# A change to a kernel

A Trainium2 kernel in Tile. Each change is traced through the code before it is run; then its result is given, and at the end why.

## The inputs

From the reference program:

~~~python
D_MODEL = 1024
BATCH = 1
SEQ = 1024
DEPTH = 1
GRID_W = 64
D_MIX = D_MODEL
D_CONV = D_MIX // 2
D_ATTN = D_MIX - D_CONV
HEAD_DIM = 64
N_HEADS = D_ATTN // HEAD_DIM
CONV_WIDTH = 31
NA_ROWS = 8
NA_COLS = 16
D_FF = -(-8 * D_MODEL // (3 * 256)) * 256
D_IN = 2 * D_CONV + 3 * D_ATTN
EPS = 1e-6
kernel_name = "hybrid_conformer_conv_neighbourhood_attn_block"
_drawn_inputs = setup_inputs
def setup_inputs(seed: int = 0) -> dict:
    key = jax.random.key(seed)
    ks = jax.random.split(key, 16)
    f32 = jnp.float32
    n = lambda k, shape, s: (jax.random.normal(k, shape, f32) * s).astype(f32)
    return {
        "x": n(ks[0], (BATCH, SEQ, D_MODEL), 1.0),
        "norm1_g": 1.0 + n(ks[1], (DEPTH, D_MODEL), 0.02),
        "w_in": n(ks[2], (DEPTH, D_MODEL, D_IN), D_MODEL ** -0.5),
        "q_norm_g": 1.0 + n(ks[3], (DEPTH, HEAD_DIM), 0.02),
        "k_norm_g": 1.0 + n(ks[4], (DEPTH, HEAD_DIM), 0.02),
        "rpb": n(ks[5], (DEPTH, N_HEADS, 2 * NA_ROWS - 1, 2 * NA_COLS - 1), 0.1),
        "dw_kernel": n(ks[6], (DEPTH, CONV_WIDTH, D_CONV), CONV_WIDTH ** -0.5),
        "dw_bias": n(ks[7], (DEPTH, D_CONV), 0.02),
        "conv_ln_g": 1.0 + n(ks[8], (DEPTH, D_CONV), 0.02),
        "conv_ln_b": n(ks[9], (DEPTH, D_CONV), 0.02),
        "w_out": n(ks[10], (DEPTH, D_MIX, D_MODEL), D_MIX ** -0.5),
        "norm2_g": 1.0 + n(ks[11], (DEPTH, D_MODEL), 0.02),
        "w_gate": n(ks[12], (DEPTH, D_MODEL, D_FF), D_MODEL ** -0.5),
        "w_up": n(ks[13], (DEPTH, D_MODEL, D_FF), D_MODEL ** -0.5),
        "w_down": n(ks[14], (DEPTH, D_FF, D_MODEL), D_FF ** -0.5),
    }
def setup_inputs(seed=0):
    import zlib
    import numpy as np
    out = dict(_drawn_inputs(seed))
    spreads = {}
    factors = {'norm1_g': 5.151,
     'q_norm_g': 8.0,
     'k_norm_g': 8.0,
     'rpb': 5.783,
     'dw_bias': 11.391,
     'conv_ln_g': 19.796,
     'conv_ln_b': 19.197,
     'norm2_g': 4.093}
    for name, (base, spread) in spreads.items():
        noise = np.random.default_rng([zlib.crc32(name.encode()), seed]).standard_normal(out[name].shape)
        drawn = base * np.exp(spread * noise) if base else spread * noise
        out[name] = __import__('jax').numpy.asarray(drawn.astype(out[name].dtype))
    for name, factor in factors.items():
        out[name] = (out[name] * factor).astype(out[name].dtype)
    return out
~~~

## The kernel

This version passes the check below. Parts that the changes do not touch are left out, as marked.

~~~python
import numpy as np
import concourse.bass as bass
import concourse.tile as tile
from concourse import bacc, bass_utils, mybir
F32 = mybir.dt.float32
F32R = mybir.dt.float32r
AF = mybir.ActivationFunctionType
OP = mybir.AluOpType
PSUM = bass.MemoryType.PSUM
P = 128
D = 1024
S = 1024
KB = D // P
DC = 512
NH = 8
HD = 64
CW = 31
FF = 2816
FB = FF // P
EPS = 1e-6
NEG = -1e30
GW = 64
AR = 12
SIDE = (16, 17, 18, 19, 20, 21, 22)
WIN = ((0, 24, 8), (8, 32, 0), (24, 32, 0), (40, 24, 0))
def layout(v):
    f = {k: np.asarray(a)[0] for k, a in v.items()}
    w_in = f["w_in"]
    ag = w_in[:, :2 * DC].reshape(KB, P, 8, P).transpose(2, 1, 0, 3)
    qkv = w_in[:, 2 * DC:].reshape(4, 2, P, 3, 512).transpose(3, 0, 2, 1, 4)
    gu = np.stack([f["w_gate"], f["w_up"]]).reshape(2, KB, P, FB, P).transpose(3, 0, 2, 1, 4)
    wd = f["w_down"].reshape(FB, P, D)
    par = np.concatenate([
        f["norm1_g"].reshape(KB, P).T,
        f["dw_kernel"].reshape(CW, 4, P).transpose(2, 1, 0).reshape(P, 4 * CW),
        f["dw_bias"].reshape(4, P).T,
        f["conv_ln_g"].reshape(4, P).T,
        f["conv_ln_b"].reshape(4, P).T,
        np.concatenate([f["q_norm_g"]] * 2)[:, None],
        np.concatenate([f["k_norm_g"]] * 2)[:, None],
        f["norm2_g"].reshape(KB, P).T,
    ], axis=1)
    xt = f["x"].T.reshape(4, 2, P, 2, 512).transpose(3, 0, 2, 1, 4)
    out = {
        "x": f["x"],
        "xp": f["x"].reshape(2, 8, 4, 16, D).transpose(4, 0, 2, 3, 1).reshape(KB, P, S),
        "xt": xt,
        "xa": np.concatenate([xt[0, 0, :, 0, :256], f["norm1_g"][:2 * P].reshape(2, P).T], axis=1),
        "ag": ag.reshape(8, P, KB * P),
        "qkv": qkv.reshape(3, 4, P, 1024),
        "wo": f["w_out"],
        "gu": gu.reshape(FB, 2, P, KB * P),
        "wd": wd,
        "rpb": f["rpb"],
        "par": par,
    }
    return {k: np.ascontiguousarray(a) for k, a in out.items()}
def body(tc, a):
    from contextlib import ExitStack
    with ExitStack() as ctx:
        build(ctx, tc, a)
def build(ctx, tc, a):
    nc = tc.nc
    pe, act, dve, pool = nc.tensor, nc.scalar, nc.vector, nc.gpsimd
    sb = ctx.enter_context(tc.tile_pool(name="sb", bufs=1))
    ps = ctx.enter_context(tc.tile_pool(name="ps", bufs=1, space=PSUM))
    ctx.enter_context(tc.manual_schedule())
    dr = ctx.enter_context(tc.tile_pool(name="dr", bufs=1, space=bass.MemoryType.DRAM))
    def T(tag, shape, bufs, name, dt=F32):
        return sb.tile(shape, dt, tag=tag, bufs=bufs, name=name)
    def G(name, dt=F32):
        return T("G", [P, 1024], 21, name, dt)
    def R(name):
        return T("R", [P, 1024], 4, name)
    def H(name, dt=F32):
        return T("H", [P, 4096], 7, name, dt)
    def ST(name, dt=F32):
        return T("st", [P, 512], 5, name, dt)
    def SM(name, n=8):
        return T("sm", [P, 8], 12, name)[:, :n]
    def mm(name):
        return ps.tile([P, 512], F32, tag="mm", bufs=4, name=name)
    def tp(name):
        return ps.tile([P, 512], F32, tag="tp", bufs=2, name=name)
    def cv(name):
        return ps.tile([P, 1024], F32, tag="cv", bufs=1, name=name)
    def split(hi, lo, src, sub=(pool,)):
        act.copy(hi, src)
        n = src.shape[-1] // len(sub)
        for i, eng in enumerate(sub):
            sl = slice(i * n, (i + 1) * n)
            eng.tensor_tensor(*[w[..., sl] for w in (lo, src, hi.bitcast(F32))], OP.subtract)
    def mac(acc, l, r, start, stop):
        (lh, ll), (rh, rl) = l, r
        pe.matmul(acc, lh, rh, start=start, stop=False, skip_group_check=True)
        pe.matmul(acc, lh, rl, start=False, stop=False, skip_group_check=True)
        pe.matmul(acc, ll, rh, start=False, stop=stop, skip_group_check=True)
    def lr(w):
        return w[:, :512], w[:, 512:]
    woven = []
    def weave():
        if woven:
            woven.pop(0)()
    def unravel():
        while woven:
            weave()
    chunks, raws = [], {}
    pos = [0, 0]
    def want(src, name, dst, sub=(pool,)):
        chunks.append((src, name, dst, sub))
    def issue():
        if pos[0] < len(chunks):
            src, name, _, _ = chunks[pos[0]]
            if pos[0] not in raws:
                raws[pos[0]] = R(name + "r")
            d = raws[pos[0]]
            if len(src.shape) == 3:
                d = d.rearrange("p (k m) -> p k m", k=src.shape[1])
            sl = slice(512 if name == "wk0" else 0, None)
            nc.sync.dma_start(d[:, sl], src[:, sl])
            pos[0] += 1
    def take(n=1, ahead=True):
        for _ in range(n):
            i = pos[1]
            while pos[0] <= i:
                issue()
            _, _, dst, sub = chunks[i]
            hi, lo = dst()
            split(hi, lo, raws.pop(i), sub)
            pos[1] += 1
            if ahead and pos[0] < i + 4:
                issue()
    def take_parts(jobs, n=4, sub=pool):
        i = pos[1]
        hi, lo = chunks[i][2]()
        w = 1024 // n
        def part(o):
            sl = slice(o, o + w)
            split(hi[:, sl], lo[:, sl], raws[i][:, sl], (sub,))
            if o + w == 1024:
                raws.pop(i)
                issue()
        pos[1] += 1
        jobs.extend(lambda o=o: part(o) for o in range(0, 1024, w))
    def g_pair(name, into):
        def dst():
            hl = (G(name + "h", F32R), G(name + "l", F32R))
            into.append(hl)
            return hl
        return dst
    def quad(name, into):
        held, n = [], [0]
        def dst():
            if not held:
                held.append(H(name, F32R))
            o = n[0] * 2048
            n[0] += 1
            hl = (held[0][:, o:o + 1024], held[0][:, o + 1024:o + 2048])
            into.append(hl)
            return hl
        return dst
# ... lines 162 to 164 left out
    for k2 in range(4):
        want(a["qkv"][1, k2], f"wk{k2}", wkq if k2 < 2 else g_pair(f"wk{k2}", wn[1]), (dve, pool))
    for c in range(4):
        for i in (1, 0):
# ... lines 169 to 173 left out
    def wo_dst(d, k0):
        def dst():
            if (d, k0 // 4) == (1, 1):
                if not woq:
                    woq.append(H(f"wo{d}{k0}", F32R))
                o = k0 % 4 * 1024
                hl = (woq[0][:, o:o + 1024], woq[0][:, o + 1024:o + 2048])
            else:
                hl = (G(f"wo{d}{k0}h", F32R), G(f"wo{d}{k0}l", F32R))
            for j in range(2):
                wo[d, k0 + j] = [w[:, j * 512:(j + 1) * 512] for w in hl]
            return hl
        return dst
    for d in range(2):
        for k0 in (4, 6, 0, 2):
            want(a["wo"][k0 * P:(k0 + 2) * P, d * 512:(d + 1) * 512].rearrange("(k p) m -> p k m", p=P),
                 f"wo{d}{k0}", wo_dst(d, k0), (pool,) * 4 if d == 0 and k0 < 4 else (dve,) if d == 1 else (pool,))
    hT = [[H(f"hT{h}{w}", F32R).rearrange("p (k s) -> p k s", s=512) for w in range(2)] for h in range(2)]
    x_t, xr = {}, {}
    FIRST, SECOND, ALL = slice(0, 256), slice(256, 512), slice(0, 512)
    def load_x(t):
        x_t[t] = G(f"x{t}")
        nc.sync.dma_start(x_t[t], a["x"][t * P:(t + 1) * P, :])
    def load_xt(h, kp, sl):
        if (h, kp) not in xr:
            xr[h, kp] = G(f"xt{h}{kp}").rearrange("p (k s) -> p k s", s=512)
        ks = slice(1, 2) if (h, kp, sl) == (0, 0, FIRST) else slice(0, 2)
        nc.sync.dma_start(xr[h, kp][:, ks, sl], a["xt"][h, kp][:, ks, sl])
    xr[0, 0] = G("xt00").rearrange("p (k s) -> p k s", s=512)
    raws[0] = R("wk0r")
    ones = ST("ones")[:, :P]
    ident = T("ident", [P, P], 1, "ident")
    par = T("par", [P, 154], 1, "par")
    one = T("one", [P, 1], 1, "one")
    xa = ST("xa")[:, :258]
    nc.sync.dma_start(xa, a["xa"])
    nc.scalar.dma_start(raws[0][:, :512], chunks[0][0][:, :512])
    nc.scalar.dma_start(par, a["par"])
    for kp in range(4):
        load_xt(0, kp, FIRST)
        if kp < 3:
            issue()
        load_xt(0, kp, SECOND)
    g1 = par[:, 0:8]
    dwk = par[:, 8:132].rearrange("p (c t) -> p c t", t=CW)
    dwb, lng, lnb = par[:, 132:136], par[:, 136:140], par[:, 140:144]
    qg, kg, g2 = par[:, 144:145], par[:, 145:146], par[:, 146:154]
    eps = T("eps", [P, 1], 1, "eps")
    dve.memset(eps, EPS)
    dve.memset(one, 1.0)
    warm = SM("warm", 1)
    act.activation(warm, eps, AF.Sqrt)
    pool.memset(ones, 1.0)
    run_up = tp("up")
    for _ in range(9):
        pe.matmul(run_up[:, :P], ones, ones, start=True, stop=True)
    pool.affine_select(ident, ones, pattern=[[-1, P]], compare_op=OP.is_equal, fill=0.0,
                       base=0, channel_multiplier=1)
    qgs = T("qgs", [P, 1], 1, "qgs")
    t1 = [dr.tile([NH, 16, 15, ncol], F32, name=f"t1{ty}") for ty, ncol in enumerate((24, 32, 24))]
    tf = {(rh, ty): dr.tile([16, 8, NH, AR * t1[ty].shape[-1]], F32, name=f"tf{rh}{ty}")
          for rh in range(2) for ty in range(3)}
    def rstd_of(ss, scale, name):
        n = ss.shape[-1]
        sd = SM(name + "d", n)
        act.activation(sd, ss, AF.Sqrt, bias=eps, scale=scale)
        r = SM(name + "r", n)
        dve.reciprocal(r, sd)
        return r
    r1 = T("r1", [P, 8], 1, "r1")
    def h_split(h, k, sl):
        src, g = xr[h, k // 2][:, k % 2, sl], g1[:, k:k + 1]
        if (h, sl) == (0, FIRST) and k < 2:
            g = xa[:, 256 + k:257 + k]
            if k == 0:
                src = xa[:, :256]
        hi, lo = [w[:, k, sl] for w in hT[h]]
        act.activation(hi, src, AF.Copy, scale=g)
        dve.scalar_tensor_tensor(lo, src, g, hi.bitcast(F32), OP.mult, OP.subtract)
    def bn_sum(t, ss=None):
        st, mv = T("bn", [P, 2, 6], 2, f"sb{t}"), SM(f"sv{t}", 2)
        ss = SM(f"s1{t}", 1) if ss is None else ss
        for i in range(2):
            dve.bn_stats(st[:, i], x_t[t][:, i * 512:(i + 1) * 512])
        dve.bn_aggr(mv, st)
        dve.scalar_tensor_tensor(ss, mv[:, 0:1], mv[:, 0:1], mv[:, 1:2], OP.mult, OP.add)
        return ss, 1.0
    def sq_sum(t, ss=None):
        ss = SM(f"s1{t}", 1) if ss is None else ss
        act.activation(cv(f"j{t}"), x_t[t], AF.Square, accum_out=ss)
        return ss, 1.0 / D
    def stats1(t):
        root1(t, *(bn_sum if t % 2 else sq_sum)(t))
    def root1(t, ss, scale):
        n = ss.shape[-1]
        sd = SM(f"sd1{t}", n)
        act.activation(sd, ss, AF.Sqrt, bias=eps, scale=scale)
        dve.reciprocal(r1[:, t:t + n], sd)
    rb = []
    def r_rows(h):
        if not rb:
            rb.append(G("rb"))
        pt = tp(f"rb{h}")
        for i in range(4):
            pe.transpose(pt[:, i * P:(i + 1) * P], r1[:, 4 * h + i:4 * h + i + 1].to_broadcast([P, P]), ident)
        dve.tensor_copy(rb[0][:, h * 512:(h + 1) * 512], pt)
    def nat(n, t, bank=mm):
        z = bank(f"z{n}{t}")
        h, o = divmod(t * P, 512)
        for k in range(KB):
            mac(z, [q[:, k, o:o + P] for q in hT[h]],
                [q[:, (k % 2) * 512:(k % 2) * 512 + 512] for q in wn[n][k // 2]], k == 0, k == KB - 1)
            weave()
        return z
    u = []
    def span(t):
        lo, hi = max(0, 15 - t), min(S, S + 15 - t)
        return slice(lo, hi), slice(lo + t - 15, hi + t - 15)
    def conv_taps():
        for c in range(4):
            while len(u) <= c or not u[c][1]:
                yield False
            uc = u[c][0]
            acc = cv(f"cv{c}")
            dve.tensor_scalar(acc, uc, dwk[:, c, 15:16], dwb[:, c:c + 1], op0=OP.mult, op1=OP.add)
            yield True
            for t in range(CW):
                if t != 15 and t not in SIDE:
                    o, i = span(t)
                    dve.scalar_tensor_tensor(acc[:, o], uc[:, i], dwk[:, c, t:t + 1], acc[:, o], OP.mult, OP.add)
                    yield True
            for _ in range(2 * len(SIDE)):
                if len(aside) <= c or not aside[c][1]:
                    side()
            dve.tensor_tensor(uc, acc, aside[c][0], OP.add)
            yield True
    aside = []
    def side_taps():
        for c in range(4):
            while len(u) <= c or not u[c][1]:
                yield
            uc = u[c][0]
            pa = G(f"pa{c}")
            aside.append([pa, False])
            for n, t in enumerate(SIDE):
                o, i = span(t)
                if n == 0:
                    pool.memset(pa[:, S - 1:], 0.0)
                    act.activation(pa[:, o], uc[:, i], AF.Copy, scale=dwk[:, c, t:t + 1])
                else:
                    pr = G(f"pr{c}{t}")
                    act.activation(pr[:, o], uc[:, i], AF.Copy, scale=dwk[:, c, t:t + 1])
                    pool.tensor_tensor(pa[:, o], pa[:, o], pr[:, o], OP.add)
                aside[c][1] = n == len(SIDE) - 1
                yield
    sides = side_taps()
    def side():
        next(sides, None)
    conv = conv_taps()
    def pump(n):
        for _ in range(n):
            if not next(conv, False):
                return
    qT, kT = H("qT").rearrange("p (c s) -> p c s", s=S), H("kT").rearrange("p (c s) -> p c s", s=S)
    def head_sq(n, t, z):
        sq, ss = ST(f"sq{n}{t}"), SM(f"s{n}{t}")
        r = r1[:, t:t + 1]
        if n == 1 and t < 4:
            act.activation(sq, z, AF.Square, scale=r)
            dve.tensor_reduce(ss, sq.rearrange("p (h d) -> p h d", d=HD), mybir.AxisListType.X, OP.add)
        else:
            for h in range(NH):
                act.activation(sq[:, h * HD:(h + 1) * HD], z[:, h * HD:(h + 1) * HD], AF.Square, scale=r,
                               accum_out=ss[:, h:h + 1])
        sd = SM(f"d{n}{t}")
        act.activation(sd, ss, AF.Sqrt, bias=eps, scale=1.0 / HD)
        return sd
    def head_scale(n, t, z, sd):
        r = SM(f"r{n}{t}")
        dve.reciprocal(r, sd)
        zn = ST(f"zn{n}{t}")
        dve.scalar_tensor_tensor(zn.rearrange("p (h d) -> p h d", d=HD), z.rearrange("p (h d) -> p h d", d=HD),
                                 r1[:, t:t + 1], r[:, :, None].to_broadcast([P, NH, HD]), OP.mult, OP.mult)
        return zn
    def head_T(n, t, zn):
        pt = tp(f"zt{n}{t}")
        for c in range(4):
            pe.transpose(pt[:, c * P:(c + 1) * P], zn[:, c * P:(c + 1) * P], ident)
        if n == 0:
            q5 = qT.rearrange("p c (h b j i) -> p c h b j i", h=2, b=4, j=16)
            p5 = pt.rearrange("p (c i b j) -> p c i b j", c=4, i=2, j=16)
            for i in range(2):
                act.activation(q5[:, :, t // 4, :, :, 2 * (t % 4) + i], p5[:, :, i], AF.Copy, scale=qgs)
        else:
            act.activation(kT[:, :, t * P:(t + 1) * P], pt.rearrange("p (c s) -> p c s", s=P), AF.Copy, scale=kg)
    vd = dr.tile([S, 512], F32, name="vd")
    def value_out(t, z):
        vs = ST(f"vs{t}")
        act.activation(vs, z, AF.Copy, scale=r1[:, t:t + 1])
        nc.scalar.dma_start(vd[t * P:(t + 1) * P, :], vs)
    pend = []
    def step(post=None, n_taps=4):
        todo = pend[:]
        pend.clear()
        if post is not None:
            pend.append(post)
        behind()
        for f in todo:
            f(n_taps)
        if not todo:
            pump(n_taps)
        side()
    def head_post(n, t, z, lag=7):
        def f(n_taps):
            sd = head_sq(n, t, z)
            pump(2 + {(1, 5): 3, (0, 1): 2}.get((n, t), 0))
            zn = head_scale(n, t, z, sd)
            pump(1)
            woven.extend([lambda: None] * lag)
            woven.append(lambda: head_T(n, t, zn))
        return f
    def glu_step(c, h, part, accs, extra=None):
        acc = accs[part] = mm(f"gl{c}{h}{part}")
        w = [q.rearrange("p (k m) -> p k m", m=P) for q in wag[1 - part, c][0]]
        for k in range(KB):
            mac(acc, [q[:, k, :] for q in w], [q[:, k, :] for q in hT[h]], k == 0, k == KB - 1)
            weave()
        if extra:
            extra(0)
        def gate(n_taps):
            sg = accs["sg"] = ST(f"sg{c}{h}")
            row = rb[0][:, h * 512:(h + 1) * 512]
            dve.tensor_tensor(sg, acc, row, OP.mult)
            act.activation(sg, sg, AF.Sigmoid)
            pump(2 if (c, h) == (1, 0) else 1)
            dve.tensor_tensor(sg, sg, row, OP.mult)
            pump(n_taps - 2)
        def val(n_taps):
            if h == 0:
                u.append([G(f"u{c}"), False])
            dve.tensor_tensor(u[c][0][:, h * 512:(h + 1) * 512], acc, accs["sg"], OP.mult)
            u[c][1] = h == 1
            pump(3)
        step((gate, val)[part])
    aside_dma = []
    def bias_tables():
        neg = G("neg")
        pool.memset(neg, NEG)
        def fill1(ty):
            n = 15 * t1[ty].shape[-1]
            nc.sync.dma_start(t1[ty].rearrange("h j u b -> (h j) (u b)"), neg[:, :n])
        def fill2(rh, ty):
            n = 3 * AR * t1[ty].shape[-1] if ty != 1 else 2 * AR * 32
            for o in range(0, NH * AR * t1[ty].shape[-1], n):
                w = min(n, NH * AR * t1[ty].shape[-1] - o)
                nc.sync.dma_start(tf[rh, ty].rearrange("j i h c -> (j i) (h c)")[:, o:o + w], neg[:, :w])
        def run(ty, j):
            b0, shift = ((max(j - 8, 0), 15), (j, 7), (min(j, 8), 7))[ty]
            o = b0 - j + shift
            nc.sync.dma_start(t1[ty][:, j, :, b0:b0 + 16], a["rpb"][:, :, o:o + 16])
        def rows_of(rh, ty, i):
            ncol = t1[ty].shape[-1]
            a0 = max(i - 4, 0) if rh == 0 else min(i, 4)
            u0 = a0 - i + (7 if rh == 0 else 3)
            nc.sync.dma_start(tf[rh, ty][:, i, :, a0 * ncol:(a0 + 8) * ncol],
                              t1[ty][:, :, u0:u0 + 8, :].rearrange("h j u b -> j h (u b)"))
        for ty in (0, 2, 1):
            fill1(ty)
        for ty in (0, 2, 1):
            aside_dma.extend(lambda ty=ty, j=j: run(ty, j) for j in range(16))
            for rh in range(2):
                aside_dma.append(lambda rh=rh, ty=ty: fill2(rh, ty))
        for ty in (0, 2, 1):
            for rh in range(2):
                aside_dma.extend(lambda rh=rh, ty=ty, i=i: rows_of(rh, ty, i) for i in range(8))
    def behind(n=6):
        for _ in range(n):
            if aside_dma:
                aside_dma.pop(0)()
    def project(n, t, post):
        z = nat(n, t)
        step(post(n, t, z))
    zs = [mm(f"z1{t}") for t in range(4)]
    def four(kp, js, ts):
        for j, t in ((j, t) for j in js for t in ts):
            k = 2 * kp + j
            mac(zs[t], [q[:, k, t * P:(t + 1) * P] for q in hT[0]],
                [q[:, j * 512:(j + 1) * 512] for q in wn[1][kp]], k == 0, k == KB - 1)
    def first_two(j):
        for part in range(2):
            for t in range(2):
                hi, lo = [q[:, j, t * P:(t + 1) * P] for q in hT[0]]
                wh, wl = [q[:, j * 512:(j + 1) * 512] for q in wn[1][0]]
                if part == 0:
                    pe.matmul(zs[t], hi, wh, start=j == 0, stop=False, skip_group_check=True)
                    pe.matmul(zs[t], lo, wh, start=False, stop=False, skip_group_check=True)
                else:
                    pe.matmul(zs[t], hi, wl, start=False, stop=False, skip_group_check=True)
    for kp in range(4):
        parts = []
        take_parts(parts, 2, dve)
        for j in range(2):
            h_split(0, 2 * kp + j, FIRST)
            parts[j]()
        for j in range(2):
            h_split(0, 2 * kp + j, SECOND)
# ... lines 480 to 485 left out
        if kp < 3:
            if kp > 0:
                four(kp, (0, 1), (0, 1))
            four(kp, (0, 1), (2, 3))
    dve.tensor_scalar(qgs, qg, HD ** -0.5, None, op0=OP.mult)
    take(1, False)
    ss = SM("s123", 2)
# ... lines 493 to 510 left out
    glu_step(0, 0, 0, accs)
    for k in range(4, KB):
        h_split(1, k, ALL)
    ss = SM("s14", 4)
    for t in range(4, 8):
        bn_sum(t, ss[:, t - 4:t - 3])
    act.activation(ss, ss, AF.Sqrt, bias=eps)
    dve.reciprocal(r1[:, 4:], ss)
    glu_step(0, 0, 1, accs)
    accs = {}
    glu_step(0, 1, 0, accs)
    glu_step(0, 1, 1, accs, lambda _: r_rows(1))
    for t in range(4, 8):
        project(1, t, head_post)
        if t in (4, 6):
            take()
        if t == 4:
            bias_tables()
    for c in range(1, 4):
        for h in range(2):
            accs = {}
            for part in range(2):
                glu_step(c, h, part, accs)
                if c < 3 and part == 0 or c == 3 and (h, part) != (1, 1):
                    take(2 if c == 3 and h == part == 0 else 1)
    for t in range(8):
        project(0, t, head_post)
        if t % 2 == 0:
            take()
    def table(rh, ty):
        n = AR * t1[ty].shape[-1]
        src = tf[rh, ty].rearrange("j i h c -> (j i) (h c)")
        if rh == 0 and ty == 0:
            parts = [(G(f"tab{k}")[:, :n * min(3, NH - 3 * k)], 3 * k) for k in range(3)]
        else:
            parts = [(H(f"tab{rh}{ty}")[:, :NH * n], 0)]
        heads = []
        for w, h0 in parts:
            nc.sync.dma_start(w, src[:, h0 * n:h0 * n + w.shape[-1]])
            heads += [w[:, o:o + n] for o in range(0, w.shape[-1], n)]
        return heads
    vwt, vw = {}, {}
    def load_vw(cb, *gs):
        c0, ncol, _ = WIN[cb]
        if gs[0] % 2 == 0:
            vwt[cb, gs[0] // 2] = G(f"vw{cb}{gs[0]}").rearrange("p (g d) -> p g d", d=512)
        w = vwt[cb, gs[0] // 2]
        for r in range(4):
            nc.sync.dma_start(w[r * ncol:(r + 1) * ncol, gs[0] % 2:gs[-1] % 2 + 1, :],
                              vd.rearrange("(g r c) d -> r c g d", r=4, c=GW)[r, c0:c0 + ncol, gs[0]:gs[-1] + 1, :])
        for g in gs:
            vw[cb, g] = w[:4 * ncol, g % 2, :]
    k4 = kT.rearrange("p c (r w) -> p c r w", w=GW)
    order = [(rh, cb) for cb in (0, 3, 1, 2) for rh in range(2)]
    tab, et, es, pTs, os_, sums, pp, mx, cvs = {}, {}, {}, {}, {}, {}, {}, {}, {}
    at = []
    def score_mm(i):
        s_, hp = divmod(i, 4)
        rh, cb = order[s_]
        t = rh * 4 + cb
        c0, ncol, _ = WIN[cb]
        s2 = cv(f"s{i}") if i > 0 and i % 2 == 0 else None
        out = []
        for hh in range(2):
            s = (mm(f"s{i}{hh}") if s2 is None else lr(s2)[hh])[:, :AR * ncol]
            pe.matmul(s, qT[hh * HD:(hh + 1) * HD, hp, t * P:(t + 1) * P],
                      k4[hh * HD:(hh + 1) * HD, hp, rh * 4:rh * 4 + AR, c0:c0 + ncol], start=True, stop=True)
            out.append(s)
        return out
    def score_max(i, hh, s):
        s_, hp = divmod(i, 4)
        rh, cb = order[s_]
        if i not in es:
            et[i] = G(f"e{i}").rearrange("p (h n) -> p h n", h=2)
            es[i] = et[i][:, :, :AR * WIN[cb][1]]
            sums[i] = SM(f"rs{i}", 2)
        mx[i, hh] = SM(f"mx{i}{hh}", 1)
        dve.tensor_tensor_reduce(out=es[i][:, hh], in0=s[hh], in1=tab[rh, cb][2 * hp + hh], scale=-1.0,
                                 scalar=3.0e38, op0=OP.add, op1=OP.min, accum_out=mx[i, hh])
    def score_exp(i, hh):
        e = es[i][:, hh]
        act.activation(e, e, AF.Exp, bias=mx.pop((i, hh)), scale=-1.0, accum_out=sums[i][:, hh:hh + 1])
    def both(i, s):
        for hh in range(2):
            score_max(i, hh, s)
            score_exp(i, hh)
    def score_norm(i):
        rs = sums.pop(i)
        dve.reciprocal(rs, rs)
        for hh in range(2):
            pool.tensor_scalar(es[i][:, hh], es[i][:, hh], rs[:, hh:hh + 1], 1.0, op0=OP.mult, op1=OP.mult)
    def flip(i):
        s_, hp = divmod(i, 4)
        m = 4 * WIN[order[s_][1]][1]
        if i % 2 == 0:
            cvs[i] = cv(f"p{i}")
        pp[i] = lr(cvs[i]) if i % 2 == 0 else [mm(f"p{i}{hh}") for hh in range(2)]
        for hh, pt in enumerate(pp[i]):
            for g in range(3):
                pe.transpose(pt[:m, g * P:(g + 1) * P], es[i][:, hh, g * m:(g + 1) * m], ident)
    def flip_out(i, hh=None):
        m = 4 * WIN[order[i // 4][1]][1]
        w = et[i][:m, :, :384]
        pTs[i] = [w[:, h].rearrange("p (n q) -> p n q", q=P) for h in range(2)]
        if hh is None:
            dve.tensor_copy(w, cvs[i].rearrange("p (h n) -> p h n", h=2)[:m, :, :384])
        else:
            act.copy(w[:, hh], pp[i][hh][:m, :384])
    def weigh(i):
        s_, hp = divmod(i, 4)
        rh, cb = order[s_]
        if hp == 0:
            os_[s_] = tp(f"o{s_}").rearrange("p (c q) -> p c q", c=4)
        for g in range(3):
            for hh in range(2):
                c = (2 * hp + hh) * HD
                pe.matmul(os_[s_][hh * HD:(hh + 1) * HD, hp], vw[cb, rh + g][:, c:c + HD], pTs[i][hh][:, g],
                          start=g == 0, stop=g == 2)
    def half(name):
        w = H(name, F32R).rearrange("p (w k s) -> p w k s", w=2, s=512)
        return w[:, 0], w[:, 1]
    def at_of(s_):
        rh, cb = order[s_]
        return [w[:, :, cb * P:cb * P + P] for w in at[rh]]
    def evac_hi(s_):
        if not at:
            at.extend(half(f"at{h}") for h in range(2))
        act.copy(at_of(s_)[0], os_[s_])
    def evac_lo(s_):
        hi, lo = at_of(s_)
        dve.tensor_tensor(lo, os_[s_], hi.bitcast(F32), OP.subtract)
    def value(t):
        z = nat(2, t, mm if t < 6 else tp)
        step(lambda n_taps: (value_out(t, z), pump(n_taps)))
    jobs = []
    def load_window(cb):
        load_vw(cb, 0, 1)
        load_vw(cb, 2, 3)
    for t in range(6):
        value(t)
        if t == 2:
            while aside_dma:
                behind()
            tab[0, 0] = table(0, 0)
        if t == 3:
            tab[1, 0] = table(1, 0)
            tab[0, 3] = table(0, 2)
    act.activation(warm, eps, AF.Exp)
    s0 = score_mm(0)
    both(0, s0)
    pump(200)
    value(6)
    load_vw(0, 0, 1)
    load_vw(0, 2)
    s1, s3 = score_mm(1), score_mm(3)
    step()
    score_norm(0)
    both(1, s1)
    both(3, s3)
    score_norm(1)
    def second():
        both(2, score_mm(2))
        score_norm(2)
    woven.extend([second] + [lambda: None] * 3 + [lambda: flip(0)])
    value(7)
    flip_out(0)
    step()
    load_vw(0, 3)
    load_window(3)
    tab[1, 3] = table(1, 2)
    xd = dr.tile([KB, P, S], F32, name="xd")
    cm, xT, acc = [], {}, {}
    OUTER, INNER = "outer", "inner"
    def cols(w, sel):
        if sel == OUTER:
            return w.rearrange("p (b q) -> p b q", b=4)[:, 0:4:3]
        return w[:, P:3 * P] if sel == INNER else w
    def proj(m, h, ks, sel=None, every=1):
        out = cols(acc[m, h], sel)
        for n, k in enumerate(ks):
            r = [cols(w[:, k % 4], sel) for w in (cm if k < 4 else at)[h]]
            mac(out, [w[:, m % 4 * P:m % 4 * P + P] for w in wo[m // 4, k]], r, k == 4 and sel != INNER, k == 3)
            if n % every == every - 1:
                weave()
    def conv_T(t):
        y = cv(f"y{t}")[:, :512] if t in (0, 3) else tp(f"y{t}")
        for c in range(4):
            pe.transpose(y[:, c * P:(c + 1) * P], u[c][0][:, t * P:(t + 1) * P], ident)
        return y
    cs = {}
    def conv_stats(t, y):
        st6, mv, sd = SM(f"bs{t}", 6), SM(f"bm{t}", 2), SM(f"bd{t}", 1)
        dve.bn_stats(st6, y)
        dve.bn_aggr(mv, st6)
        act.activation(sd, mv[:, 1:2], AF.Sqrt, bias=eps)
        cs[t] = y, mv, sd
        if 1 <= t <= 4:
            conv_scale(t - 1)
        if t >= 4:
            conv_scale(t)
# ... lines 711 to 723 left out
    def conv_silu(h, c):
        y = tp(f"z{h}{c}")
        for i in range(4):
            pe.transpose(y[:, i * P:(i + 1) * P], xh[4 * h + i][:, c * P:(c + 1) * P], ident)
        act.activation(y, y, AF.Silu, bias=lnb[:, c:c + 1], scale=lng[:, c:c + 1])
        hi, lo = [w[:, c].rearrange("p (b j i) -> p b j i", b=4, j=16) for w in cm[h]]
        split(hi, lo, y.rearrange("p (i b j) -> p b j i", b=4, j=16), (dve,))
    xh = []
    def load_xT(m):
        xT[m] = G(f"xT{m}")
        nc.sync.dma_start(xT[m], a["xp"][m])
    def resid(m, h):
        w = xT[m][:, h * 512:(h + 1) * 512]
        dve.tensor_tensor(w, acc[m, h], w, OP.add)
        nc.sync.dma_start(xd[m][:, h * 512:(h + 1) * 512], w)
    def fill(m, *ks):
        if not acc:
            act.activation(warm, eps, AF.Sqrt)
        if (m, 0) not in acc:
            acc[m, 0] = mm(f"pj{m}0")
        proj(m, 0, ks, OUTER)
    for i in range(4, 32, 2):
        if i == 4:
            tab[0, 1] = tab[0, 2] = table(0, 1)
        if i == 8:
            tab[1, 1] = tab[1, 2] = table(1, 1)
        if i in (8, 12):
            load_window(i // 6)
# ... lines 752 to 801 left out
    ATTN, CONV = (4, 5, 6, 7), (0, 1, 2, 3)
# ... lines 803 to 805 left out
    take()
    while pos[0] < min(len(chunks), pos[1] + 4):
        issue()
    for m in range(2, 4):
        acc[m, 0] = mm(f"pj{m}0")
        proj(m, 0, ATTN)
    cc = cv("pj01")
# ... lines 813 to 834 left out
    ssum, rn, rows = {}, {}, {}
    def square(m, h, eng=pool):
        sq = ST(f"sq2{m}{h}")
        act.activation(sq, xT[m][:, h * 512:(h + 1) * 512], AF.Square)
        if h not in ssum:
            ssum[h] = sq
        else:
            eng.tensor_tensor(ssum[h], ssum[h], sq, OP.add)
    def token_sums(h):
        pt = tp(f"ss{h}")
        for t in range(4):
            pe.matmul(pt[:, t:t + 1], ssum[h][:, t * P:(t + 1) * P], one, start=True, stop=True)
        sd, rn[h] = SM(f"r2{h}d", 4), SM(f"r2{h}r", 4)
        act.activation(sd, pt[:, :4], AF.Sqrt, bias=eps, scale=1.0 / D)
        dve.reciprocal(rn[h], sd)
    def token_rows(h):
        rows[h] = tp(f"rw{h}")
        for t in range(4):
            pe.transpose(rows[h][:, t * P:(t + 1) * P], rn[h][:, t:t + 1].to_broadcast([P, P]), ident)
    def norm2(k, h):
        w = xT[k][:, h * 512:(h + 1) * 512]
        dve.scalar_tensor_tensor(w, w, g2[:, k:k + 1], rows[h], OP.mult, OP.mult)
    HK, QF = KB // 2, FB // 2
    raw_gu, top, tsum = {}, {}, {}
    def load_gu(i, j):
        if i < FB:
            raw_gu[i, j] = R(f"gu{i}{j}")
            nc.sync.dma_start(raw_gu[i, j], a["gu"][ms[i], j])
    tqs = {}
    def tq_slot(name, q, dt=F32):
        if name not in tqs:
            tqs[name] = H(name, dt)
        return tqs[name][:, q * 1024:(q + 1) * 1024]
    def t_sums(i, ns):
        (b11, b21), (b12, b22) = lr(raw_gu[i, 0]), lr(raw_gu[i, 1])
        for n in ns:
            if n in (1, 3):
                if i > 1:
                    tsum[i, n // 2] = G(f"ts{i}{n}")
                else:
                    tsum[i, n // 2] = tq_slot("tqa", 2 * i + n // 2)
            o = lr(tsum[i, (n - 1) // 2])[(n - 1) % 2]
            l, r = ((b12, b11), (b22, lr(tsum[i, 0])[0]), (b22, b12), (b21, lr(tsum[i, 0])[1]))[n - 1]
            dve.tensor_tensor(o, l, r, OP.subtract)
    ORDER = ("m1", "m6", "m7", "m2", "m5", "m4", "m3")
# ... lines 880 to 882 left out
    PARTS = {"m1": {-7: ("P1", "P6"), -5: ("P2", "P5", "P7"), -3: ("P3", "P4")},
             "m2": {-1: ("P1", "P6"), 0: ("P2", "P5", "P7"), 2: ("P3", "P4")}}
    FIRST_I = {"m1": 4, "m2": 6}
    parted = lambda i, p: i >= FIRST_I.get(p, FB)
    products += [(i, p) for i in range(2, FB) for p in ORDER if not parted(i, p) and (i > 3 or p not in ("m1", "m2"))]
    starts = {i: products.index((i, "m6")) for i in range(2, FB, 2)}
    parts_at = {}
# ... lines 890 to 893 left out
    LEAD = {"load": 2, "P1": -2, "P6": -2, "P7": -2, "P4": -1}
    EARLY = [(i, p) for i0, ps_ in ((0, ("m1", "m2", "m7", "m4", "m6", "m5")), (2, ("m1", "m2")), (0, ("m3",))) for p in ps_
             for i in (i0, i0 + 1)]
    tasks = [(EARLY.index(ip) if ip in EARLY else n, ip) for n, ip in enumerate(products)]
    for n, gs in parts_at.items():
        for m, i, g in gs:
            tasks += [(n - LEAD[q] - 0.5, (m, i, q)) for q in (("load",) if "P1" in g else ()) + g if q in LEAD]
    tasks.sort(key=lambda w: w[0])
    quad, raw4, sum4 = {}, {}, {}
    def prep_part(m, i, p):
        j, o = (m, i), 512 * (m == "m2")
        if p == "load":
            raw4[j] = G(f"qr{i}{m}")
            for b in range(2):
                nc.sync.dma_start(raw4[j][:, b * 512:(b + 1) * 512], a["gu"][ms[i + b], 0][:, o:o + 512])
            return
        w = raw4[j]
        w11, w12, w21, w22 = [w[:, o:o + 256] for o in range(0, 1024, 256)]
        if p == "P1":
            quad[j, 0] = lr(G(f"qa{i}{m}", F32R))
            split(*quad[j, 0], w[:, :512], (pool,))
        elif p == "P6":
            sum4[j] = G(f"qs{i}{m}")
            s1, s2, s3, s4 = [sum4[j][:, o:o + 256] for o in range(0, 1024, 256)]
            for o, l, r, op in ((s1, w21, w22, OP.add), (s2, s1, w11, OP.subtract),
                                (s3, w11, w21, OP.subtract), (s4, w12, s2, OP.subtract)):
                dve.tensor_tensor(o, l, r, op)
            quad[j, 1] = lr(G(f"qb{i}{m}", F32R))
            split(*quad[j, 1], sum4[j][:, :512], (pool,))
        elif p == "P7":
            quad[j, 2] = lr(G(f"qc{i}{m}", F32R))
            split(*quad[j, 2], sum4[j][:, 512:], (pool,))
        else:
            t = ST(f"qd{i}{m}", F32R)
            quad[j, 3] = t[:, :256], t[:, 256:]
            split(*quad[j, 3], w22, (pool,))
    tok_raw, tok4, tmp4, pair_sl = {}, {}, {}, [None]
    TOK_AT = {1: (0, 0), 2: (1, 1), 3: (0, 1), 4: (1, 0)}
    def quarter_of(m, q):
        k, c = divmod(q, 2)
        k = 2 * k + HK * (m == "m2")
        return [w[:, k:k + 2, c * 256:c * 256 + 256] for w in h2]
    def tok_sum(m, n):
        g, c = TOK_AT[n]
        if (m, g) not in tok_raw:
            tok_raw[m, g] = G(f"qt{m}{g}").rearrange("p (c k s) -> p c k s", c=2, s=256)
        for k in range(2):
            x11, x12, x21, x22 = [xT[2 * q + k + HK * (m == "m2")][:, e:e + 256] for q in range(2) for e in (0, 256)]
            s1, s2 = [tok_raw[m, TOK_AT[w][0]][:, TOK_AT[w][1], k] if (m, TOK_AT[w][0]) in tok_raw else None for w in (1, 2)]
            l, r = {1: (x12, x11), 3: (x22, x12), 2: (x22, s1), 4: (x21, s2)}[n]
            dve.tensor_tensor(tok_raw[m, g][:, c, k], l, r, OP.subtract)
    def tok_split(m, n):
        g, c = TOK_AT[n]
        if n == 4:
            tok4[m, n] = quarter_of(m, 1)
        else:
            t = G(f"qT{n}{m}", F32R).rearrange("p (w k s) -> p w k s", w=2, s=256)
            tok4[m, n] = [t[:, 0], t[:, 1]]
        split(*tok4[m, n], tok_raw[m, g][:, c], (pool,))
    TOK = {17: [(tok_split, "m1", 2)], 18: [(tok_split, "m1", 1)], 19: [(tok_split, "m1", 3)], 21: [(tok_split, "m1", 4)],
# ... lines 954 to 976 left out
        to = gt if m == "m1" else sl
# ... lines 978 to 1013 left out
    def block(r, k):
        return xT[k % HK + HK * (r[1] == "2")][:, 512 * (r[0] == "2"):512 * (r[0] == "2") + 512]
    def left(n, k, what, sub=dve):
# ... lines 1017 to 1029 left out
        if what == "sub":
            sub.tensor_tensor(lo, block(o, k), hi.bitcast(F32), OP.subtract)
    def lefts(n, sub=(dve,) * 4, first=None, upto=HK):
        for k in range(HK + 1):
            if k < HK:
                first(k) if first else left(n, k, "sum")
            if 0 < k <= upto:
                left(n, k - 1, "split", sub[k - 1])
    def h2_one(k):
        norm2(k, 0)
        split(h2[0][:, k], h2[1][:, k], xT[k][:, :512])
# ... lines 1041 to 1066 left out
    sd = dr.tile([QF, P, 7 * 512], F32, name="sd")
    LEFT = {"m1": "A11", "m2": "A12", "m3": "S4", "m4": "A22", "m5": "S1", "m6": "S2", "m7": "S3"}
# ... lines 1069 to 1072 left out
        first = p in ("m1", "m6", "m7") or alone
# ... lines 1074 to 1085 left out
    def gate2(i, acc):
        dve.tensor_tensor(acc, acc, u2[i], OP.add)
        act.activation(acc, acc, AF.Silu)
    def up2(i, r, acc):
        dve.tensor_tensor(r, acc, r, OP.mult)
        keep(i, 1, r)
# ... lines 1092 to 1130 left out
            def f(n):
                o, x, y, op = ((s1, g21, g22, OP.add), (s2, s1, g11, OP.subtract),
                               (s3, g11, g21, OP.subtract), (s4, g12, s2, OP.subtract))[n]
                dve.tensor_tensor(o, x, y, op)
                if n in (1, 3):
                    nc.sync.dma_start(sd[k][:, n // 2 * 1024:n // 2 * 1024 + 1024], q[n // 2])
            extra.extend(lambda n=n: f(n) for n in range(4))
    seen, extra = set(), []
    SEQ = ("m1", "m2", "m6", "m5", "m7", "m3", "m4")
    COL = {"m1": 4, "m2": 5, "m6": 1, "m5": 0, "m7": 2, "m3": 3, "m4": 6}
    items = [(p, k) for p in SEQ for k in range(QF)]
    wd, sraw, blk, t2, ops, om = {}, {}, {}, {}, {}, {}
    def load_wd(k, h):
        if k not in wd:
            if k < 18:
                wd[k] = G(f"wd{k}")
            else:
                if k == 18:
                    om["wd"] = H("wdh")
                wd[k] = om["wd"][:, (k - 18) * 1024:(k - 17) * 1024]
        nc.sync.dma_start(wd[k][:, h * 512:(h + 1) * 512], a["wd"][k, :, h * 512:(h + 1) * 512])
# ... lines 1152 to 1166 left out
    def t2_at(k):
        if 0 not in t2:
            t2[0] = H("t2")
        return (t2[0] if k < 8 else om["m1"])[:, k % 8 * 512:k % 8 * 512 + 512]
# ... lines 1171 to 1194 left out
    def prep_items(n):
        for _ in range(n):
            prep_item(n_prep[0])
            n_prep[0] += 1
    after = {1: lambda: (act.activation(warm, eps, AF.Silu), [norm2(k, 1) for k in range(HK)], lefts("S3", upto=2)),
             3: lambda: [left("S3", k, "split") for k in (2, 3)],
             4: lambda: lefts("A22", first=lambda k: norm2(k + HK, 1)),
             5: lambda: lefts("S2"),
             6: lambda: [left("S1", k, "sum cast") for k in range(HK)],
             7: lambda: left("S1", 0, "sub"),
# ... lines 1205 to 1242 left out
    GA = [mm(f"A{t}d") for t in range(4)]
    GB = [tp("B0d"), tp("B1d"), *lr(cv("B2d"))]
    res = {}
    def load_res(p, t):
        tok, d = {"m2": (0, 0), "m3": (0, 1), "m4": (1, 0), "m7": (1, 1)}[p]
        res[p, t] = ST(f"res{p}{t}")
        nc.sync.dma_start(res[p, t], xd[4 * d + t][:, tok * 512:(tok + 1) * 512])
    def store(p, t, w, queue=None, o=0):
        tok, d = {"m2": (0, 0), "m3": (0, 1), "m4": (1, 0), "m7": (1, 1)}[p]
        o += tok * 512
        (queue or (nc.scalar if p == "m4" else nc.sync)).dma_start(a["out"][4 * d + t][:, o:o + w.shape[-1]], w)
    def quarter(w, o, t):
        return w[:, o + t * 512:o + t * 512 + 512]
# ... lines 1256 to 1275 left out
    def add_res(p, t):
        w = {"m7": quarter(om["u"], 2048, t), "m3": quarter(om["m1"], 2048, t), "m4": quarter(om["u"], 0, t)}[p]
        pool.tensor_tensor(w, w, res[p, t], OP.add)
    def down(n, t):
        p, k = items[n]
        acc, q = (GA if p in ("m1", "m2", "m7", "m4") else GB)[t], ops[n]
        mac(acc, [q[:, 2 + h, t * P:(t + 1) * P] for h in range(2)], [q[:, h] for h in range(2)],
            k == 0 and p in ("m1", "m6", "m7"), k == QF - 1)
# ... lines 1284 to 1316 left out
def kernel(**inputs):
# ... lines 1318 to 1320 left out
    for k, v in arrays.items():
        ins[f"in_{k}"] = v
        aps[k] = nc.dram_tensor(f"in_{k}", v.shape, mybir.dt.from_np(v.dtype), kind="ExternalInput").ap()
    aps["out"] = nc.dram_tensor("out_0_dram", (KB, P, S), F32, kind="ExternalOutput").ap()
# ... lines 1325 to 1330 left out
~~~

## The check

Each version is built for the chip and then run in the instruction-level simulator with its race detector on. The run must end, and the outputs must be finite and agree with the reference within bounds. A version can fail by a data race, a semaphore race, a deadlock, NaN or inf, wrong values, a read of memory that it has not written, or a refusal by the build. The simulator fills memory that was never written with NaN and refuses most reads of bytes that still belong to an earlier tile. Tile gives a tile its slot at its first write; tiles of one tag take their slots in the order in which the code first writes them, while other ready work may be reordered; a deadlock over slots is found when the kernel is built.

## Change 1, to the kernel above

~~~diff
--- before.py
+++ after.py
@@ -20,9 +20,10 @@
 EPS = 1e-6
 NEG = -1e30
 GW = 64
-AR = 12
+AR = (11, 12)
 SIDE = (16, 17, 18, 19, 20, 21, 22)
-WIN = ((0, 24, 8), (8, 32, 0), (24, 32, 0), (40, 24, 0))
+WIN = ((0, 23), (8, 31), (24, 31), (40, 24))
+NCOL = (23, 31, 24)
 def layout(v):
     f = {k: np.asarray(a)[0] for k, a in v.items()}
     w_in = f["w_in"]
@@ -230,8 +231,8 @@
     pool.affine_select(ident, ones, pattern=[[-1, P]], compare_op=OP.is_equal, fill=0.0,
                        base=0, channel_multiplier=1)
     qgs = T("qgs", [P, 1], 1, "qgs")
-    t1 = [dr.tile([NH, 16, 15, ncol], F32, name=f"t1{ty}") for ty, ncol in enumerate((24, 32, 24))]
-    tf = {(rh, ty): dr.tile([16, 8, NH, AR * t1[ty].shape[-1]], F32, name=f"tf{rh}{ty}")
+    t1 = [dr.tile([NH, 16, 15, ncol], F32, name=f"t1{ty}") for ty, ncol in enumerate(NCOL)]
+    tf = {(rh, ty): dr.tile([16, 8, NH, AR[rh] * NCOL[ty]], F32, name=f"tf{rh}{ty}")
           for rh in range(2) for ty in range(3)}
     def rstd_of(ss, scale, name):
         n = ss.shape[-1]
@@ -420,19 +421,19 @@
         neg = G("neg")
         pool.memset(neg, NEG)
         def fill1(ty):
-            n = 15 * t1[ty].shape[-1]
+            n = 15 * NCOL[ty]
             nc.sync.dma_start(t1[ty].rearrange("h j u b -> (h j) (u b)"), neg[:, :n])
         def fill2(rh, ty):
-            n = 3 * AR * t1[ty].shape[-1] if ty != 1 else 2 * AR * 32
-            for o in range(0, NH * AR * t1[ty].shape[-1], n):
-                w = min(n, NH * AR * t1[ty].shape[-1] - o)
+            n = (3 if ty != 1 else 2) * AR[rh] * NCOL[ty]
+            for o in range(0, NH * AR[rh] * NCOL[ty], n):
+                w = min(n, NH * AR[rh] * NCOL[ty] - o)
                 nc.sync.dma_start(tf[rh, ty].rearrange("j i h c -> (j i) (h c)")[:, o:o + w], neg[:, :w])
         def run(ty, j):
             b0, shift = ((max(j - 8, 0), 15), (j, 7), (min(j, 8), 7))[ty]
             o = b0 - j + shift
             nc.sync.dma_start(t1[ty][:, j, :, b0:b0 + 16], a["rpb"][:, :, o:o + 16])
         def rows_of(rh, ty, i):
-            ncol = t1[ty].shape[-1]
+            ncol = NCOL[ty]
             a0 = max(i - 4, 0) if rh == 0 else min(i, 4)
             u0 = a0 - i + (7 if rh == 0 else 3)
             nc.sync.dma_start(tf[rh, ty][:, i, :, a0 * ncol:(a0 + 8) * ncol],
@@ -538,10 +539,10 @@
         if t % 2 == 0:
             take()
     def table(rh, ty):
-        n = AR * t1[ty].shape[-1]
+        n = AR[rh] * NCOL[ty]
         src = tf[rh, ty].rearrange("j i h c -> (j i) (h c)")
         if rh == 0 and ty == 0:
-            parts = [(G(f"tab{k}")[:, :n * min(3, NH - 3 * k)], 3 * k) for k in range(3)]
+            parts = [(G(f"tab{k}")[:, :4 * n], 4 * k) for k in range(2)]
         else:
             parts = [(H(f"tab{rh}{ty}")[:, :NH * n], 0)]
         heads = []
@@ -551,8 +552,8 @@
         return heads
     vwt, vw = {}, {}
     def load_vw(cb, *gs):
-        c0, ncol, _ = WIN[cb]
-        if gs[0] % 2 == 0:
+        c0, ncol = WIN[cb]
+        if (cb, gs[0] // 2) not in vwt:
             vwt[cb, gs[0] // 2] = G(f"vw{cb}{gs[0]}").rearrange("p (g d) -> p g d", d=512)
         w = vwt[cb, gs[0] // 2]
         for r in range(4):
@@ -560,21 +561,36 @@
                               vd.rearrange("(g r c) d -> r c g d", r=4, c=GW)[r, c0:c0 + ncol, gs[0]:gs[-1] + 1, :])
         for g in gs:
             vw[cb, g] = w[:4 * ncol, g % 2, :]
+    def load_first():
+        c0, ncol = WIN[0]
+        w = vwt["first"] = G("vwf").rearrange("p (g d) -> p g d", d=512)
+        for r in range(AR[0]):
+            for g in range(2):
+                a0, a1 = max(r * ncol, g * P), min((r + 1) * ncol, g * P + P)
+                if a0 < a1:
+                    t = r * GW + c0 + a0 - r * ncol
+                    nc.sync.dma_start(w[a0 - g * P:a1 - g * P, g, :], vd[t:t + a1 - a0, :])
     k4 = kT.rearrange("p c (r w) -> p c r w", w=GW)
     order = [(rh, cb) for cb in (0, 3, 1, 2) for rh in range(2)]
     tab, et, es, pTs, os_, sums, pp, mx, cvs = {}, {}, {}, {}, {}, {}, {}, {}, {}
     at = []
+    def width(s_):
+        rh, cb = order[s_]
+        return AR[rh] * WIN[cb][1]
+    def groups(s_):
+        n, m = width(s_), P if s_ == 0 else 4 * WIN[order[s_][1]][1]
+        return [slice(o, min(o + m, n)) for o in range(0, n, m)]
     def score_mm(i):
         s_, hp = divmod(i, 4)
         rh, cb = order[s_]
         t = rh * 4 + cb
-        c0, ncol, _ = WIN[cb]
+        c0, ncol = WIN[cb]
         s2 = cv(f"s{i}") if i > 0 and i % 2 == 0 else None
         out = []
         for hh in range(2):
-            s = (mm(f"s{i}{hh}") if s2 is None else lr(s2)[hh])[:, :AR * ncol]
+            s = (mm(f"s{i}{hh}") if s2 is None else lr(s2)[hh])[:, :width(s_)]
             pe.matmul(s, qT[hh * HD:(hh + 1) * HD, hp, t * P:(t + 1) * P],
-                      k4[hh * HD:(hh + 1) * HD, hp, rh * 4:rh * 4 + AR, c0:c0 + ncol], start=True, stop=True)
+                      k4[hh * HD:(hh + 1) * HD, hp, rh * 4:rh * 4 + AR[rh], c0:c0 + ncol], start=True, stop=True)
             out.append(s)
         return out
     def score_max(i, hh, s):
@@ -582,7 +598,7 @@
         rh, cb = order[s_]
         if i not in es:
             et[i] = G(f"e{i}").rearrange("p (h n) -> p h n", h=2)
-            es[i] = et[i][:, :, :AR * WIN[cb][1]]
+            es[i] = et[i][:, :, :width(s_)]
             sums[i] = SM(f"rs{i}", 2)
         mx[i, hh] = SM(f"mx{i}{hh}", 1)
         dve.tensor_tensor_reduce(out=es[i][:, hh], in0=s[hh], in1=tab[rh, cb][2 * hp + hh], scale=-1.0,
@@ -600,32 +616,34 @@
         for hh in range(2):
             pool.tensor_scalar(es[i][:, hh], es[i][:, hh], rs[:, hh:hh + 1], 1.0, op0=OP.mult, op1=OP.mult)
     def flip(i):
-        s_, hp = divmod(i, 4)
-        m = 4 * WIN[order[s_][1]][1]
         if i % 2 == 0:
             cvs[i] = cv(f"p{i}")
         pp[i] = lr(cvs[i]) if i % 2 == 0 else [mm(f"p{i}{hh}") for hh in range(2)]
         for hh, pt in enumerate(pp[i]):
-            for g in range(3):
-                pe.transpose(pt[:m, g * P:(g + 1) * P], es[i][:, hh, g * m:(g + 1) * m], ident)
+            for g, k in enumerate(groups(i // 4)):
+                pe.transpose(pt[:k.stop - k.start, g * P:(g + 1) * P], es[i][:, hh, k], ident)
     def flip_out(i, hh=None):
-        m = 4 * WIN[order[i // 4][1]][1]
-        w = et[i][:m, :, :384]
+        gs = groups(i // 4)
+        m, n = gs[0].stop, len(gs) * P
+        w = et[i][:m, :, :n]
         pTs[i] = [w[:, h].rearrange("p (n q) -> p n q", q=P) for h in range(2)]
         if hh is None:
-            dve.tensor_copy(w, cvs[i].rearrange("p (h n) -> p h n", h=2)[:m, :, :384])
+            dve.tensor_copy(w, cvs[i].rearrange("p (h n) -> p h n", h=2)[:m, :, :n])
         else:
-            act.copy(w[:, hh], pp[i][hh][:m, :384])
+            act.copy(w[:, hh], pp[i][hh][:m, :n])
     def weigh(i):
         s_, hp = divmod(i, 4)
         rh, cb = order[s_]
         if hp == 0:
             os_[s_] = tp(f"o{s_}").rearrange("p (c q) -> p c q", c=4)
-        for g in range(3):
+        gs = groups(s_)
+        for g, k in enumerate(gs):
+            n = k.stop - k.start
+            v = vwt["first"][:, g, :] if s_ == 0 else vw[cb, rh + g]
             for hh in range(2):
                 c = (2 * hp + hh) * HD
-                pe.matmul(os_[s_][hh * HD:(hh + 1) * HD, hp], vw[cb, rh + g][:, c:c + HD], pTs[i][hh][:, g],
-                          start=g == 0, stop=g == 2)
+                pe.matmul(os_[s_][hh * HD:(hh + 1) * HD, hp], v[:n, c:c + HD], pTs[i][hh][:n, g],
+                          start=g == 0, stop=g == len(gs) - 1)
     def half(name):
         w = H(name, F32R).rearrange("p (w k s) -> p w k s", w=2, s=512)
         return w[:, 0], w[:, 1]
@@ -660,7 +678,8 @@
     both(0, s0)
     pump(200)
     value(6)
-    load_vw(0, 0, 1)
+    load_first()
+    load_vw(0, 1)
     load_vw(0, 2)
     s1, s3 = score_mm(1), score_mm(3)
     step()
~~~

### Trace

1. Hunks in order.
- Constants: `AR` becomes (11, 12) per row half; `WIN` widths become 23, 31, 31, 24; `NCOL` is new.
- DRAM `t1`, `tf` are sized from `NCOL` and `AR[rh]`.
- `fill1`, `fill2`, `rows_of` take the new widths.
- `table`: `tab[0,0]` becomes two G tiles of four heads.
- `load_vw`: allocates on `(cb, gs[0]//2) not in vwt`.
- `load_first`: new G tile `vwf`, read from `vd`.
- `width`, `groups`: new helpers.
- `score_mm`, `score_max`: PSUM `mm`/`cv` scores and `es` cut to `width`.
- `flip`: transposes per group into `cv` halves (even i) or `mm` tiles (odd i).
- `flip_out`: copies `[:m, :, :n]`, with `m = gs[0].stop`.
- `weigh`: matmuls over `[:n]` partitions per group.
- Driver: `load_first(); load_vw(0, 1)` replaces `load_vw(0, 0, 1)`.

2. Do the narrower windows still cover every key? For cb 0, `b0 = max(j-8,0)` is at most 7, so `b0+16` is at most 23 = `NCOL[0]`. For ty 1, `b0 = j` is at most 15, end 31. For ty 2, `min(j,8)+16` is at most 24. For rh 0, `a0 = max(i-4,0)` is at most 3, so `a0+8` is 11 = `AR[0]`. For rh 1, `min(i,4)+8` is 12. All slices fit their tiles exactly.

3. Table fills. `fill1` reads 345, 465 and 360 columns of `neg`, below 1024. `fill2` chunk widths: (0,0) 759, (1,0) 828, (0,1) 682, (1,1) 744, (0,2) 792, (1,2) 864, all below 1024; the loop with `min` reaches `NH*AR*NCOL`. `tab[0,0]`: n = 253, 4n = 1012 columns in a 1024 tile, offsets 0 and 1012 of 2024; eight heads come out. The H tables hold at most 8·372 = 2976 of 4096 columns.

4. Score shapes. Widths by s_: order is (0,0),(1,0),(0,3),(1,3),(0,1),(1,1),(0,2),(1,2), giving 253, 276, 264, 288, 341, 372, 341, 372. Each is within one 512-column bank, and matches the table head width `AR[rh]*NCOL[ty]`, since cb 3 uses `table(·, 2)` (24) and cb 1, 2 use `table(·, 1)` (31). `k4` rows reach `4+12 = 16`, columns `40+24 = 64`. The matmul writes the full `width` that `score_max` reads.

5. Groups. s_=0: m = 128, slices 0:128 and 128:253 (125). s_=1: 92, 92, 92. s_=2: 96, 96, 72. s_=3: 96 three times. s_=4 and 6: 124, 124, 93. s_=5 and 7: 124 three times. Every rh 0 block now has a short last group; before the change all groups were equal.

6. `load_first`. Row 0: g 0, keys 0..23, t = 0. Row 5: keys 115..138 split into g 0 partitions 115..128 (t = 320) and g 1 partitions 0..10 (t = 320+128−115 = 333). Row 10: keys 230..253, g 1 partitions 102..125, t = 640..663. So g 1 has partitions 0..124 written and `weigh` reads `v[:125]`. Who wrote `vd` up to row 662 (tile 5)? `value(5)`'s post is run by the `step` inside `value(6)`, which precedes `load_first()`; Tile orders the DMAs on the DRAM tile. `load_vw(0, 1)` needs tokens 256..511 and `load_vw(0, 2)` tokens to 767, also written by then.

7. `load_vw` allocation. `load_vw(0, 1)`: key (0,0) is absent, so tile `vw01` is made and half 1 is written. `load_vw(0, 2)` makes (0,1); `load_vw(0, 3)` reuses it. `vw[0,0]` is never set, and is not needed: s_=0 uses `vwf`, s_=1 uses `vw[0,1..3]`. G count: `tab[0,0]` loses one tile, `vwf` adds one, so the peak at that point is unchanged, though `vwf` is freed after s_=0.

8. Does `flip_out(0)` read PSUM that `flip(0)` did not write? `flip(0)` makes `cvs[0] = cv("p0")`, a fresh tile of the one `cv` slot, and writes for each hh `pt[:128, 0:128]` (g 0) and `pt[:125, 128:256]` (g 1). `flip_out(0)` is called with `hh=None`, so `m = 128`, `n = 256`, and `dve.tensor_copy(w, cvs[0]...[:128, :, :256])` reads partitions 125..127 at columns 128..255 and 640..767. A transpose with a 125-partition output leaves those partitions alone: the Trainium skill, "PSUM — Partial Sum Buffer", states that on the inactive partitions of a written quadrant the data stays untouched. So no instruction writes those bytes under `p0`.

9. Who owns those bytes? The slot was last held by `s2 = cv("s2")` from `second()`, which wrote columns :253 of each half on all 128 partitions, and earlier by the `cv{c}` accumulators, which wrote all 1024 columns. The bytes therefore belong to earlier tiles, and the simulator refuses such a read. This follows from the addresses alone and holds on every schedule.

10. Would the result survive apart from that? `weigh` reads `pTs[i][hh][:n, g]` with n = 125, so the stale rows never enter a matmul; `et[0][:128, :, :256]` is all overwritten by the copy. The output values would agree, but the refused read comes before any output.

11. Later trips repeat the fault: s_=2 reads partitions 72..95 at columns 256..383, s_=4 and 6 read partitions 93..123, from `cv` for even i and `mm` for odd i via `act.copy`. The loop that calls them (lines 752 to 801) is left out; the finding rests on the printed `flip_out(0)`.

12. Is anything refused at build? Transpose outputs are fp32, start at partition 0, and lie within one bank; matmul contractions of 125, 72 and 93 partitions start at partition 0. The `weigh` group opens with `start=g == 0` for each hh, on separate quadrants 0–63 and 64–127. The moving operand `[11, 23]` with row step 64 is a plain element stride. DMAs into `vwf` start at partitions such as 115 through dim 0, which the DMA access rule allows. The slot counts of step 7 give no cycle.

13. Weighing. The index arithmetic of tables, windows and values holds. The certain fault is the copy in `flip_out(0)`, which reads partitions 125..127 of the short second group in `p0`, bytes still held by earlier `cv` tiles. It is met before any NaN could spread or any output is compared. The forecast is a refused read of another tile's data.

Verdict before the run: it reads memory that it has not written, or goes out of bounds (chance of passing: 10 in 100).

### Result

The version read memory that it had not written, or went out of bounds.

~~~text
RuntimeError: Attempt to read data for psum tensor p0_2172 (id: 74) accessed memory that's potentially conflicting with
  - cv3_1845 (line 87, 
~~~

## Trying a fix

Steps 8 and 9 found this: the refused psum tensor is `p0`, the named earlier holder is `cv3`, and the list of holders is cut after it. Step 11's short groups share the slip. `flip_out` must copy the last group at its own height, in both branches.

~~~diff
--- before.py
+++ after.py
@@ -628,8 +628,11 @@
         w = et[i][:m, :, :n]
         pTs[i] = [w[:, h].rearrange("p (n q) -> p n q", q=P) for h in range(2)]
-        if hh is None:
-            dve.tensor_copy(w, cvs[i].rearrange("p (h n) -> p h n", h=2)[:m, :, :n])
-        else:
-            act.copy(w[:, hh], pp[i][hh][:m, :n])
+        last = gs[-1].stop - gs[-1].start
+        parts = [(m, slice(0, n))] if last == m else [(m, slice(0, n - P)), (last, slice(n - P, n))]
+        for rows_, sl in parts:
+            if hh is None:
+                dve.tensor_copy(w[:rows_, :, sl], cvs[i].rearrange("p (h n) -> p h n", h=2)[:rows_, :, sl])
+            else:
+                act.copy(w[:rows_, hh, sl], pp[i][hh][:rows_, sl])
     def weigh(i):
         s_, hp = divmod(i, 4)
~~~

For `flip_out(0)` the copies cover 128 partitions of the first group and 125 of the second, exactly what `flip(0)` writes. Stale rows of `et` stay unread, because `weigh` stops at `n`. No tile is added, so slot counts stay as in the version that built. The extra copies come after the transposes by Tile's dependencies. The remaining risk is a later fault that the refusal hid, most likely in the left-out loop or in the `vwf` loads. Chance of passing: 88 in 100.

The patched version passed the check.

The run confirms the patch: it passed the check, though the patched version was not run on a chip. It cures the fault, since each copy now reads the partitions that its transposes wrote. It gives up no part of the change; where the last group is short, it splits the evacuation into two copies. `flip` is another place to mend, with transposes of full height from a source whose extra columns are defined.

## Why change 1 failed

The deciding rule is the check's: most reads of bytes that still belong to an earlier tile are refused, this `dve.tensor_copy` among them, whether or not the values are used later. Before the change every group of a block had the same height, 4 times the window width, so one copy of `[:m]` read only partitions that the transposes had written.

Only the checker objects: the code shows `weigh` reading `pTs[i][hh][:n, g]`, so the stale rows enter no matmul, and the Trainium skill, "PSUM — Partial Sum Buffer", states that such unwritten bytes keep old data and stay readable. Not run on a chip.

The trace in hindsight. Step 8 decided it, and it holds. The widths (253, 276, 264, 288, 341, 372), groups, fill sizes and `load_first` offsets, recomputed, agree with the code. The message bears out step 9's ownership in part: `cv3` is one of the accumulators named there. Step 11 rested on the left-out loop and was not reached in the failing run; the patch covers those short groups by the same lines, and the patched version ran through to the end. That the run started bears out step 12: the build accepted the operands and slot counts. The pass fits step 10's view that the output values agree, but it is the patched version's, which reads no stale rows; that they would have done no harm rests on the slices in `weigh`.

To carry over. When a change makes the groups of a PSUM transpose unequal, compare the partition range that each transpose writes with the range that the one evacuating copy reads, for the shortest group.
